# A change to a kernel

A Trainium2 kernel in Tile. Each change is traced through the code before it is run; then its result is given, and at the end why.

## The inputs

From the reference program:

~~~python
D_MODEL = 1024
BATCH = 1
SEQ = 512
DEPTH = 2
GRID_W = 64
CTX_LEN = 256
ROPE_BASE = 10000.0
LN_EPS = 1e-6
RMS_EPS = 1e-6
RET_HEADS = 4
RET_HEAD_DIM = 128
RET_WIDTH = RET_HEADS * RET_HEAD_DIM
RET_CHUNK = 128
MLA_HEADS = 4
MLA_Q_RANK = 384
MLA_KV_RANK = 256
MLA_NOPE = 128
MLA_ROPE = 64
MLA_V = 128
MLA_WIDTH = MLA_HEADS * MLA_V
ATTN_BLOCK = 128
LRU_WIDTH = 512
LRU_BLOCKS = 8
LRU_BLOCK = LRU_WIDTH // LRU_BLOCKS
LRU_C = 8.0
LRU_CONV = 4
SSD_HEADS = 8
SSD_HEAD_DIM = 64
SSD_WIDTH = SSD_HEADS * SSD_HEAD_DIM
SSD_GROUPS = 2
SSD_STATE = 128
SSD_CONV = 4
SSD_CHUNK = 128
SSD_XBC = SSD_WIDTH + 2 * SSD_GROUPS * SSD_STATE
N_BRANCH = 4
BRANCH_WIDTH = 512
D_FF = 2816
FFN_CONV = 3
DEEPNORM_ALPHA = (2 * DEPTH) ** 0.25
DEEPNORM_BETA = (8 * DEPTH) ** -0.25
IN_SPLITS = (N_BRANCH * D_MODEL, RET_WIDTH, RET_WIDTH, RET_WIDTH, RET_WIDTH, MLA_Q_RANK, MLA_KV_RANK, MLA_ROPE, LRU_WIDTH, LRU_WIDTH, SSD_WIDTH, SSD_XBC, 2 * SSD_HEADS)
IN_WIDTH = sum(IN_SPLITS)
~~~

The reference program's inputs, by name, type and shape:

~~~text
x: float32 [1, 512, 1024]
c: float32 [1, 1024]
ctx: float32 [1, 256, 1024]
c_ctx: float32 [1024]
ada_w: float32 [2, 1024, 6144]
ada_b: float32 [2, 6144]
w_in: float32 [2, 1024, 9424]
ret_decay: float32 [2, 2, 4]
ret_gn_w: float32 [2, 512]
ret_gn_b: float32 [2, 512]
mla_q_norm: float32 [2, 384]
mla_w_uq: float32 [2, 384, 768]
mla_kv_norm: float32 [2, 256]
mla_w_ukv: float32 [2, 256, 1024]
lru_conv_w: float32 [2, 4, 512]
lru_conv_b: float32 [2, 512]
lru_gate_w: float32 [2, 2, 2, 8, 64, 64]
lru_gate_b: float32 [2, 2, 2, 512]
lru_lambda: float32 [2, 2, 512]
ssd_conv_w: float32 [2, 4, 1024]
ssd_conv_b: float32 [2, 1024]
ssd_dt_bias: float32 [2, 2, 8]
ssd_a_log: float32 [2, 2, 8]
ssd_d: float32 [2, 8]
ssd_norm_w: float32 [2, 512]
w_branch: float32 [2, 4, 512, 1024]
w_out: float32 [2, 1024, 1024]
ln1_w: float32 [2, 1024]
ln1_b: float32 [2, 1024]
ffn_w_up: float32 [2, 1024, 5632]
ffn_conv_w: float32 [2, 3, 5632]
ffn_conv_b: float32 [2, 5632]
ffn_w_down: float32 [2, 2816, 1024]
ln2_w: float32 [2, 1024]
ln2_b: float32 [2, 1024]
~~~

## The kernel

This version passes the check below. Parts that the changes do not touch are left out, as marked.

~~~python
import numpy as np
import concourse.bass as bass
import concourse.tile as tile
from concourse import mybir
F32 = mybir.dt.float32
F32R = mybir.dt.float32r
AF = mybir.ActivationFunctionType
ALU = mybir.AluOpType
AX = mybir.AxisListType
PSUM = bass.MemoryType.PSUM
DRAM = bass.MemoryType.DRAM
P = 128
D = 1024
DEPTH = 2
SEQ = 512
CTX = 256
T = CTX + SEQ
NT = T // P
D_FF = 2816
NF = D_FF // P
LN_EPS = 1e-6
RMS_EPS = 1e-6
ALPHA = (2 * DEPTH) ** 0.25
RET_SCALE = 128 ** -0.5
MLA_SCALE = 192 ** -0.5
# ... lines 26 to 42 stand in the diff
_PO = {}
_n = 0
for _name, _w in (("gn_w", 4), ("gn_b", 4), ("qn", 3), ("kvn", 2), ("lcw", 16), ("lcb", 4), ("lgb", 16), ("lam", 8), ("scw", 32), ("scb", 8), ("snw", 4), ("fcw", 132), ("fcb", 44)):
    _PO[_name] = (_n, _w)
# ... lines 47 to 55 stand in the diff
    def nm(p):
        uid[0] += 1
        return f"{p}{uid[0]}"
    from contextlib import ExitStack
    with ExitStack() as ctx:
        E = ctx.enter_context
        cp = E(tc.tile_pool(name="cp", bufs=1))
        lp = E(tc.tile_pool(name="lp", bufs=1))
        sm = E(tc.tile_pool(name="sm", bufs=4))
        tp = E(tc.tile_pool(name="tp", bufs=4))
        wp = E(tc.tile_pool(name="wp", bufs=3))
# ... lines 67 to 69 left out
        pg = E(tc.tile_pool(name="pg", bufs=4, space=PSUM))
        pc = E(tc.tile_pool(name="pc", bufs=4, space=PSUM))
        act, dve, pool, pe, sy = nc.scalar, nc.vector, nc.gpsimd, nc.tensor, nc.sync
        def S(dt=F32, w=T):
            return cur[-1].tile([P, w], dt, tag="q" if w == 512 and len(cur) == 2 else "s", name=nm("s"), **({"bufs": N_HALF} if w == 512 and len(cur) == 2 else {}))
        def G():
            return pg.tile([P, 512], F32, tag="g", name=nm("g"))
        def C():
            return pc.tile([P, 512], F32, tag="c", name=nm("c"))
# ... lines 79 to 85 stand in the diff
            if s2 is None:
                dve.tensor_scalar(out=o, in0=a, scalar1=s1, scalar2=None, op0=op0)
            else:
                dve.tensor_scalar(out=o, in0=a, scalar1=s1, scalar2=s2, op0=op0, op1=op1)
        def stt(o, a, s, b, op0, op1):
            dve.scalar_tensor_tensor(out=o, in0=a, scalar=s, in1=b, op0=op0, op1=op1)
        MUL, ADD, SUB, MAX, MIN = ALU.mult, ALU.add, ALU.subtract, ALU.max, ALU.min
        cst = cp.tile([P, NCONST], F32, name="cst")
        sy.dma_start(out=cst, in_=const)
        def K(name):
            o, w = _CO[name]
            return cst[:, o:o + w]
        ident = K("ident")
        cosr = K("cosr").rearrange("p (a o b) -> p a o b", a=4, o=1)
# ... lines 100 to 118 stand in the diff
            if shape is None:
                return hi, lo
            a, b = shape
            return (hi[:, 0:f].rearrange("p (a b) -> p a b", a=a), lo[:, 0:f].rearrange("p (a b) -> p a b", a=a))
        def split(src, hi, lo):
            act.copy(hi, src)
# ... lines 125 to 129 left out
        def fm(wh, wl, nk, x, segs):
            res = []
            for off, n in segs:
                ps = G()
                for k in range(nk):
                    xh, xl = x[k]
                    mm3(ps[:, 0:n], wh[:, k, :], wl[:, k, :], xh[:, off:off + n], xl[:, off:off + n], k == 0, k == nk - 1)
                res.append((ps, off, n))
            return res
        def tm(units, cols, x, pairs):
            ps = {p: G().rearrange("p (a b) -> p a b", a=2) for p in pairs}
            nk_all = sum(n for _, n in units)
            k = 0
            for (wh, wl), n in units:
                for kk in range(n):
                    xh, xl = x[k]
                    for p in pairs:
                        for a in range(2):
                            t0 = (2 * p + a) * P
                            o = ps[p][:, a, 0:cols]
                            sh, sl = xh[:, t0:t0 + P], xl[:, t0:t0 + P]
                            wkh, wkl = wh[:, kk, :], wl[:, kk, :]
                            first = k == 0 and a == 0
                            last = k == nk_all - 1 and a == 1
                            pe.matmul(o, lhsT=sh, rhs=wkh, start=first, stop=False, skip_group_check=True)
                            pe.matmul(o, lhsT=sl, rhs=wkh, start=False, stop=False, skip_group_check=True)
                            pe.matmul(o, lhsT=sh, rhs=wkl, start=False, stop=last, skip_group_check=True)
                    k += 1
            return ps
# ... lines 159 to 174 left out
        sy.dma_start(out=cct, in_=cc)
# ... lines 176 to 178 left out
        sc = cp.tile([P, 8, 4], F32R, name="sc")
        ts(cth, cth, 0.5, MUL)
        sc32 = cth.rearrange("p (a b) -> p a b", a=8)
        act.copy(sc[:, :, 0:2], sc32)
        tt(sc[:, :, 2:4], sc32, sc[:, :, 0:2].bitcast(F32), SUB)
        modc = [cp.tile([P, 4, 2, 8], F32, name=f"modc{l}") for l in range(DEPTH)]
# ... lines 185 to 200 stand in the diff
                    continue
                wh, wl = unit(ada_w[l, b, u], shape=(2, 512))
                for kk in range(2):
# ... lines 204 to 210 stand in the diff
            if vec in MODV:
                for j in range(4):
                    pe.matmul(p2[:, 2 * j:2 * j + 2], lhsT=r5[:, j * P:(j + 1) * P], rhs=sel[0:5, :], start=j == 0, stop=j == 3, skip_group_check=True)
                o = modc[l][:, MODV[vec], :, 4 * half:4 * half + 4]
                i = p2[:, 0:8].rearrange("p (j s) -> p s j", s=2)
                if vec in (1, 4):
                    ts(o, i, 1.0, ADD)
                else:
# ... lines 219 to 225 stand in the diff
            for b in blocks:
                ada_block(l, b)
                yield
        def drain(g, n=10 ** 9):
            for _ in range(n):
                if next(g, "end") == "end":
                    return
        def ln_stats(halves, eps=LN_EPS):
# ... lines 234 to 238 left out
            rs = small(2, "rs")
# ... lines 240 to 242 left out
        def to_hT(l, which, pair, xh, hT):
            strm = 1 if pair == 0 else 0
            t0 = 2 * pair * P
            mc = modc[l]
            for kp in range(4):
                ps = C().rearrange("p (k a b) -> p k a b", k=2, a=2)
                for k2 in range(2):
                    k = 2 * kp + k2
                    for a in range(2):
                        pe.transpose(ps[:, k2, a, :], xh[a][k // 4][:, (k % 4) * P:(k % 4 + 1) * P], ident)
                for k2 in range(2):
                    k = 2 * kp + k2
                    tmp = T256()
                    pk = ps[:, k2, :, :].rearrange("p a b -> p (a b)")
                    if k2:
                        ts(tmp, pk, mc[:, 2 * which + 1, strm, k:k + 1], MUL, mc[:, 2 * which, strm, k:k + 1], ADD)
                    else:
                        act.activation(out=tmp, in_=pk, func=AF.Identity, bias=mc[:, 2 * which, strm, k:k + 1], scale=mc[:, 2 * which + 1, strm, k:k + 1])
                    split(tmp, hT[k][0][:, t0:t0 + 256], hT[k][1][:, t0:t0 + 256])
        def new_hT():
            return [(hp.tile([P, T], F32R, tag="h", name=nm("hh")), hp.tile([P, T], F32R, tag="h", name=nm("hl"))) for _ in range(8)]
        def normalise(halves, dst, on_act=False):
# ... lines 265 to 273 left out
        def load_gate(l, which, s):
            bc = {}
# ... lines 276 to 278 left out
            return bc
        def load_bc(l, which):
            bc = load_gate(l, which, 0)
            for i, n in enumerate("wb"):
                for h in range(2):
                    t = S(w=512)
# ... lines 285 to 305 stand in the diff
                    tt(m[h], m[h], bc["w", h], MUL)
                    tt(m[h], m[h], bc["b", h], ADD)
                    sy.dma_start(out=dst[t][:, 512 * h:512 * (h + 1)], in_=m[h])
                if again:
                    x = [S(w=512), S(w=512)]
                    normalise(m, x, True)
                    xs.append(x)
            return xs
        def pair_of(t, p):
            with tc.high_priority(offset=100):
                hi, lo = T256(F32R, "v"), T256(F32R, "v")
                split(t[:, 2 * p * P:(2 * p + 2) * P], hi, lo)
            return [(hi[:, a * P:(a + 1) * P], lo[:, a * P:(a + 1) * P]) for a in range(2)]
        def tm_whole(w, nk, x, p):
# ... lines 320 to 327 stand in the diff
            return ps
        def tm_wide(units, nk, xsl):
            ps = [[G(), G()] for _ in range(2)]
            for k in range(nk):
                wh, wl = units(k)
                x = xsl(k)
                for a in range(2):
                    xh, xl = x[a]
                    for h in range(2):
                        cs = slice(512 * h, 512 * (h + 1))
# ... lines 338 to 341 left out
        def conv(ps, dst, wcol, bcol, taps):
            left = (taps - 1) // 2
            for p, off, n in ps:
                act.activation(out=dst[:, off:off + n], in_=p[:, 0:n], func=AF.Identity, bias=bcol, scale=wcol(left))
                for k in range(taps):
                    s = k - left
                    if s == 0:
                        continue
                    a, b = max(0, -s), n - max(0, s)
# ... lines 351 to 359 stand in the diff
                return v[:, o + a:o + (w if b is None else b)]
            q["V"] = V
# ... lines 362 to 364 left out
            u = small(16, "z")
# ... lines 366 to 421 stand in the diff
            qp = (1, 2, 0) if full else (1, 2)
            qq, kk, vv, gg = {}, {}, {}, {}
            def project(dst, h, pairs):
                us = [(unit(W(), shape=(4, 256)), 4) for _ in range(2)]
                ps = tm(us, 256, hT, pairs)
# ... lines 427 to 430 left out
            def gate(h):
                wh, wl = unit(W(), shape=(8, 128))
# ... lines 433 to 437 left out
            def core(h):
# ... lines 439 to 485 left out
                for c0, cn in ((2, 4),) + (((0, 2),) if full else ()):
# ... lines 487 to 515 left out
                    cs = slice(c0 * P, (c0 + cn) * P)
                    t = S(w=512)
                    act.activation(out=t[:, 0:cn * P], in_=yT[:, 0:cn * P], func=AF.Identity, bias=q["gn"][:, 4 + h:5 + h], scale=q["gn"][:, h:h + 1])
                    tt(gs[:, cs], gs[:, cs], t[:, 0:cn * P], MUL)
                    split(gs[:, cs], oT[0][:, cs], oT[1][:, cs])
                outs.append(oT)
            both = (1, 2, 0)
# ... lines 523 to 528 stand in the diff
            core(0)
# ... lines 530 to 539 left out
        def mla_proj(q, W, hT, full, lat, kr, dt):
# ... lines 541 to 583 left out
            for name, src, nk, ps_, vn in (("kv", b, 2, (1, 2, 0), "kvn"), ("q", a, 3, qp, "qn")):
                for k in range(nk):
                    hi, lo = S(F32R), S(F32R)
                    lat[name, k] = (hi, lo)
                    for grp in ((1, 2), (0,)):
                        if grp[0] not in ps_:
                            continue
                        ps = C()
                        for i, p in enumerate(grp):
                            for t in range(2):
                                j = 2 * i + t
                                pe.transpose(ps[:, j * P:(j + 1) * P], src[p][:, t, k * P:(k + 1) * P], ident)
                        n = 2 * len(grp) * P
# ... lines 597 to 626 stand in the diff
            segs = [SEG_L] + ([SEG_C] if full else [])
            ql = [lat["q", k] for k in range(3)]
            kl = [lat["kv", k] for k in range(2)]
            qn = []
            for u in range(2):
                wh, wl = unit(WQ(u), 768, shape=(6, 128))
                for j in range(2):
                    t = S()
                    for ps, off, n in fm(wh[:, 3 * j:3 * j + 3, :], wl[:, 3 * j:3 * j + 3, :], 3, ql, segs):
                        act.copy(t[:, off:off + n], ps[:, 0:n])
# ... lines 637 to 689 stand in the diff
                    for gi, t in enumerate(grp):
                        qs = slice(t * P, (t + 1) * P)
                        ksegs = [SEG_L, SEG_C] if t >= 2 else [SEG_C]
                        sps = []
                        mx = small(2, "mx")
# ... lines 695 to 701 stand in the diff
                            tt(mx[:, 0:1], mx[:, 0:1], mx[:, 1:2], MAX)
                        ts(mx[:, 0:1], mx[:, 0:1], -MLA_SCALE, MUL)
                        pr_ = S()
                        sums = small(2, "sums")
                        for i, (ps, off, n) in enumerate(sps):
                            act.activation(out=pr_[:, off:off + n], in_=ps[:, 0:n], func=AF.Exp, bias=mx[:, 0:1], scale=MLA_SCALE, accum_out=sums[:, i:i + 1])
# ... lines 708 to 731 left out
        def lru(q, W, WG, hT, full, outs):
# ... lines 733 to 735 left out
            gm = None
            for f in range(4):
                wh, wl = unit(W(), shape=(8, 128))
# ... lines 739 to 741 left out
                wh, wl = unit(W(), shape=(8, 128))
                gps = fm(wh, wl, 8, hT, ([SEG_C] if full else []) + [SEG_L])
                gg, t = S(), S()
                for p, off, n in gps:
                    act.copy(gg[:, off:off + n], p[:, 0:n])
                act.activation(out=t[:, osl], in_=gg[:, osl], func=AF.Square)
                ts(t[:, osl], t[:, osl], 0.044715, MUL, 1.0, ADD)
                tt(t[:, osl], t[:, osl], gg[:, osl], MUL)
                act.activation(out=t[:, osl], in_=t[:, osl], func=AF.Tanh, scale=GELU_C)
# ... lines 751 to 758 stand in the diff
                    t0, t1, a_, = S(), S(), S()
                    for g, dst in ((0, t0), (1, t1)):
                        i = 4 * (f % 2) + 2 * d + g
                        j = 8 * d + 4 * g + f
                        for off, n in (SEG_C, SEG_L):
                            z = C()
# ... lines 765 to 789 left out
        def ssd(q, W, hT, dt, full, outs):
# ... lines 791 to 797 left out
            tt(x3, dt, q["dtb"].rearrange("p (o x) -> p o x", o=1).to_broadcast([P, 6, 16]), ADD)
            exp_negabs(e, x, 96)
            log1p_of(lgp, e, 96)
            stt(dtt.rearrange("p c x o -> p (c x o)"), x, 0.0, lgp, MAX, ADD)
            dA3 = dA.rearrange("p (c x) -> p c x", c=6)
            tt(dA3, dt2, q["a"].to_broadcast([P, 6, 16]), MUL)
# ... lines 804 to 811 stand in the diff
            cdec = lp.tile([P, 6, 16, 1], F32, tag="cdec", name=nm("cdec"))
            wst = lp.tile([P, 6, 16, 1], F32, tag="wst", name=nm("wst"))
            eac = lp.tile([P, 6, 16, 1], F32, tag="eac", name=nm("eac"))
            w3 = wst.rearrange("p c x o -> p c (x o)")
            tt(w3, ps, ac, SUB)
            act.activation(out=cdec.rearrange("p c x o -> p c (x o)"), in_=ps, func=AF.Exp)
# ... lines 818 to 831 stand in the diff
                def xbc(i, segs):
                    wh, wl = unit(W(), shape=(8, 128))
                    ps = fm(wh, wl, 8, hT, segs)
                    u, t = S(), S()
                    conv(ps, u, lambda k: scw[:, 8 * k + i:8 * k + i + 1], scw[:, 32 + i:33 + i], 4)
                    sl = slice(segs[0][0], T)
# ... lines 838 to 867 left out
                for d, order in ((0, (0, 1, 2, 3, 4, 5)), (1, (1, 0, 5, 4, 3, 2))):
# ... lines 869 to 871 left out
                    for i, c in enumerate(order[:-1]):
# ... lines 873 to 880 left out
                        else:
                            src = sd[c // 3][:, c % 3, :]
# ... lines 883 to 887 left out
                for hl in range(4):
# ... lines 889 to 891 left out
                    gm = []
                    for d in range(2):
                        col = 8 * d + h
                        for s_ in range(2):
                            tt(xd[:, d, 3 * s_:3 * s_ + 3, :], xt[s_][:, :, hc], dtt[:, 3 * s_:3 * s_ + 3, col, :].to_broadcast([P, 3, 64]), MUL)
                        L = S()
# ... lines 898 to 906 stand in the diff
                        act.activation(out=L[:, sl], in_=L[:, sl], func=AF.Exp)
                        tt(L[:, sl], L[:, sl], cb[d].rearrange("p a b -> p (a b)")[:, sl], MUL)
                        gm.append(L3)
                    ps = C()[:, 0:384].rearrange("p (a b) -> p a b", a=6)
# ... lines 911 to 913 left out
                    for s_ in range(2):
                        c0 = max(3 * s_, qch[0])
# ... lines 916 to 993 left out
        def phase(n):
            cur[:] = [None] * (n - 1) + [None]
            cm = tc.tile_pool(name=nm("ph"), bufs=(N_SLOT, N_SLOT_FF)[n - 1], reuse_waits="tile")
# ... lines 997 to 999 left out
        res = [xin[t * P:(t + 1) * P, :] for t in range(NT)]
# ... lines 1001 to 1012 left out
        first = {p: first_pair(p) for p in (1, 2, 0)}
# ... lines 1014 to 1017 left out
        prep = layer_prep(0)
        from itertools import chain
        ada_rest = chain(ada_all(0, (4, 5, 8, 9, 6, 7, 10, 11)), ada_all(1, (2, 3, 0, 1, 4, 5, 8, 9, 6, 7, 10, 11)))
        for l in range(DEPTH):
# ... lines 1022 to 1044 left out
                        credit[0] = min(credit[0], 0.0)
            def queue(b, o, first=False, last=False):
# ... lines 1047 to 1088 stand in the diff
            segs = [SEG_L] + ([SEG_C] if full else [])
            sv = [None] * NF
            def up(i, pieces):
                if sv[i] is None:
                    sv[i] = S()
# ... lines 1094 to 1101 stand in the diff
                            t = S(w=512)
                            act.activation(out=t[:, 0:n], in_=g[:, 0:n], func=AF.Tanh)
                            stt(g[:, 0:n], t[:, 0:n], 1.0, g[:, 0:n], ADD, MUL)
                            gs.append(g)
# ... lines 1106 to 1118 stand in the diff
                hT = new_hT()
            for p in pairs:
                if p == 0:
                    bc.update(load_gate(l, 1, 1))
# ... lines 1123 to 1138 stand in the diff
    def put(name, a):
        o, w = _CO[name]
        c[:a.shape[0], o:o + w] = a
    i = np.arange(P)
    put("ident", np.eye(P, dtype=f))
    for dim, cn, sn in ((128, "cosr", "sinr"), (64, "cosm", "sinm")):
# ... lines 1145 to 1151 left out
    put("posf", np.maximum(d, 0))
    put("posb", np.maximum(-d, 0))
    put("mu", d >= 0)
    put("ml", d <= 0)
# ... lines 1156 to 1161 stand in the diff
    a = {k: np.asarray(v) for k, v in inputs.items()}
    L = DEPTH
# ... lines 1164 to 1184 left out
        pvs.append(np.concatenate([col(g[n]) for n in ("ret_gn_w", "ret_gn_b", "mla_q_norm", "mla_kv_norm", "lru_conv_w", "lru_conv_b", "lru_gate_b", "lru_lambda", "ssd_conv_w", "ssd_conv_b", "ssd_norm_w")] + [col(fcw), col(g["ffn_conv_b"])], 1))
# ... lines 1186 to 1225 left out
        lg = np.zeros((4, 2, 2, P, P), np.float32)
# ... lines 1227 to 1229 left out
        lg = lg.reshape(2, 8, P, P).transpose(0, 2, 1, 3).reshape(2, P, 1024)
# ... lines 1231 to 1258 left out
~~~

## The check

Each version is built for the chip and then run in the instruction-level simulator with its race detector on. The run must end, and the outputs must be finite and agree with the reference within bounds. A version can fail by a data race, a semaphore race, a deadlock, NaN or inf, wrong values, a read of memory that it has not written, or a refusal by the build. The simulator fills memory that was never written with NaN and refuses most reads of bytes that still belong to an earlier tile. Tile gives a tile its slot at its first write; tiles of one tag take their slots in the order in which the code first writes them, while other ready work may be reordered; a deadlock over slots is found when the kernel is built.

## Change 1, to the kernel above

~~~diff
--- before.py
+++ after.py
@@ -26,17 +26,22 @@
 GELU_C = (2.0 / np.pi) ** 0.5
 SEG_C = (0, CTX)
 SEG_L = (CTX, SEQ)
+N_T = 4
+N_O = 4
+N_W = 0
+N_WR = 3
+N_WL = 3
+N_WH = 4
 N_SLOT = 27
 F_RET, F_MLAP, F_MLAU, F_MLAC = 16, 40, 40, 0
 F_SSD0, F_SSDS, F_SSDH, F_SSDI, F_LRU = 0, 10, 10, 10, 10
 N_SLOT_FF = 22
-N_HALF = 10
-N_UP = 3
-O_UP = 500
+N_HALF = 9
+N_EARLY = (6, 6)
 WHOLE = (2, 0)
 _CO = {}
 _n = 0
-for _name, _w in (("ident", 128), ("cosr", 256), ("sinr", 256), ("cosm", 128), ("sinm", 128), ("posf", 128), ("posb", 128), ("mu", 128), ("ml", 128), ("rowf", 128), ("rowb", 128), ("col", 2), ("sel", 2)):
+for _name, _w in (("ident", 128), ("cosr", 256), ("sinr", 256), ("cosm", 128), ("sinm", 128), ("posf", 128), ("posb", 128), ("mu", 128), ("ml", 128), ("rowf", 128), ("rowb", 128), ("col", 2), ("sel", 2), ("two", 16)):
     _CO[_name] = (_n, _w)
     _n += _w
 NCONST = _n
@@ -47,9 +52,6 @@
     _n += _w
 NPV = _n
 NPR = 48
-TCOPT = dict(schedule_with_timeline_sim=False)
-def MARK(nc, name):
-    pass
 def trunk(tc, xin, cc, const, pv, pr, rows, ada_b, ada_w, w_in, w_uq, w_ukv, w_lg, w_br, w_out, w_up, w_dn, out):
     nc = tc.nc
     uid = [0]
@@ -79,7 +81,9 @@
         def small(n, tag="sm", dt=F32):
             return sm.tile([P, n], dt, tag=tag, name=nm(tag))
         def T256(dt=F32, tag="t"):
-            return tp.tile([P, 256], dt, tag=tag, name=nm("t"), bufs=3 if tag == "t" else 4)
+            return tp.tile([P, 256], dt, tag=tag, name=nm("t"), bufs=N_T if tag == "t" else 4)
+        def O():
+            return tp.tile([P, 512], F32, tag="o", name=nm("o"), bufs=N_O)
         def tt(o, a, b, op):
             dve.tensor_tensor(out=o, in0=a, in1=b, op=op)
         def ts(o, a, s1, op0, s2=None, op1=None):
@@ -100,19 +104,24 @@
         sinr = K("sinr").rearrange("p (a o b) -> p a o b", a=4, o=1)
         cosm = K("cosm").rearrange("p (a o b) -> p a o b", a=4, o=1)
         sinm = K("sinm").rearrange("p (a o b) -> p a o b", a=4, o=1)
-        identr = cp.tile([16, 16], F32R, name="identr")
-        act.copy(identr, ident[0:16, 0:16])
+        two = cp.tile([48, 16], F32R, name="two")
+        act.copy(two, K("two")[0:48, :])
         nhalf = cp.tile([P, 16], F32, name="nhalf")
         dve.memset(nhalf, -0.5)
         def rpow(o, a):
             pool.tensor_tensor(out=o, in0=a, in1=nhalf[:, 0:a.shape[-1]], op=ALU.pow)
+        def W4(tag, n, dt=F32R):
+            return wp.tile([P, 1024], dt, tag="w" if N_W else tag, name=nm(tag), bufs=N_W or n)
+        def whole(ap, f=1024):
+            t = W4("wr", N_WR, F32)
+            sy.dma_start(out=t[:, 0:f], in_=ap[:, 0:f])
+            return t
         def unit(ap, f=1024, shape=None):
             with tc.high_priority(offset=100):
-                raw = wp.tile([P, 1024], F32, tag="wr", name=nm("wr"))
-                sy.dma_start(out=raw[:, 0:f], in_=ap[:, 0:f])
-                hi = wp.tile([P, 1024], F32R, tag="wh", name=nm("wh"))
+                raw = whole(ap, f)
+                hi = W4("wh", N_WH)
                 act.copy(hi[:, 0:f], raw[:, 0:f])
-                lo = wp.tile([P, 1024], F32R, tag="wl", name=nm("wl"))
+                lo = W4("wl", N_WL)
                 for c in range(0, f, 512):
                     e = min(f, c + 512)
                     tt(lo[:, c:e], raw[:, c:e], hi[:, c:e].bitcast(F32), SUB)
@@ -185,16 +194,15 @@
         modr = [dp.tile([2, 2, 2, 512], F32, name=f"modr{l}") for l in range(DEPTH)]
         sel = K("sel")
         MODV = {0: 0, 1: 1, 3: 2, 4: 3}
-        def ada_block(l, b, whole=False):
-            r5 = sm.tile([5, 512], F32, tag="row", name=nm("r5"), bufs=2)
-            if whole:
+        def ada_block(l, b, unsplit=False):
+            r5 = O()[0:5, :]
+            if unsplit:
                 dve.memset(r5, 0.0)
             sy.dma_start(out=r5[4:5, :], in_=ada_b[l:l + 1, b * 512:(b + 1) * 512])
             ps = G()
             for u in range(4):
-                if whole:
-                    raw = wp.tile([P, 1024], F32, tag="wr", name=nm("wr"))
-                    sy.dma_start(out=raw, in_=ada_w[l, b, u])
+                if unsplit:
+                    raw = whole(ada_w[l, b, u])
                     for kk in range(2):
                         k = 2 * u + kk
                         pe.matmul(ps[0:2, :], lhsT=sc32[:, k, :], rhs=raw[:, kk * 512:(kk + 1) * 512], start=k == 0, stop=k == 7)
@@ -204,7 +212,7 @@
                     k = 2 * u + kk
                     pe.matmul(ps[0:4, :], lhsT=sc[:, k, :], rhs=wh[:, kk, :], start=k == 0, stop=False)
                     pe.matmul(ps[0:4, :], lhsT=sc[:, k, :], rhs=wl[:, kk, :], start=False, stop=k == 7)
-            nr = 2 if whole else 4
+            nr = 2 if unsplit else 4
             act.copy(r5[0:nr, :], ps[0:nr, :])
             vec, half = b // 2, b % 2
             p2 = C()
@@ -219,7 +227,7 @@
                     dve.tensor_copy(o, i)
             else:
                 pe.matmul(p2[0:2, :], lhsT=sel[0:5, :], rhs=r5, start=True, stop=True)
-                g2 = sm.tile([2, 512], F32, tag="row", name=nm("g2"), bufs=2)
+                g2 = O()[0:2, :]
                 act.activation(out=g2, in_=p2[0:2, :], func=AF.Copy, scale=0.5 if vec == 2 else 1.0)
                 sy.dma_start(out=modr[l][0 if vec == 2 else 1, :, half, :], in_=g2)
         def ada_all(l, blocks):
@@ -285,21 +293,26 @@
                     sy.dma_start(out=t, in_=rows[l, 2 * which + i:2 * which + i + 1, 512 * h:512 * (h + 1)].to_broadcast([P, 512]))
                     bc[n, h] = t
             return bc
-        def post_norm(pair, ps, res, bc, dst, again):
+        def load_res(pair, res):
+            rs = {}
+            for a in range(2):
+                for h in range(2):
+                    r = rs[a, h] = S(w=512)
+                    sy.dma_start(out=r, in_=res[2 * pair + a][:, 512 * h:512 * (h + 1)])
+            return rs
+        def post_norm(pair, ps, rs, bc, dst, again):
             s = 1 if pair == 0 else 0
             o = {}
             with tc.high_priority(offset=600):
                 for a in range(2):
                     for h in range(2):
-                        o[a, h] = tp.tile([P, 512], F32, tag="o", name=nm("o"), bufs=6)
+                        o[a, h] = O()
                         tt(o[a, h], ps[a][h], bc["g", s, h], MUL)
             xs = []
             for a in range(2):
                 t = 2 * pair + a
                 for h in range(2):
-                    r = S(w=512)
-                    sy.dma_start(out=r, in_=res[t][:, 512 * h:512 * (h + 1)])
-                    stt(o[a, h], r, ALPHA, o[a, h], MUL, ADD)
+                    stt(o[a, h], rs[a, h], ALPHA, o[a, h], MUL, ADD)
                 m = [o[a, 0], o[a, 1]]
                 normalise(m, m, True)
                 for h in range(2):
@@ -320,8 +333,7 @@
             ps = [[G(), G()] for _ in range(2)]
             for k in range(nk):
                 with tc.high_priority(offset=100):
-                    raw = wp.tile([P, 1024], F32, tag="wr", name=nm("wr"))
-                    sy.dma_start(out=raw, in_=w(k))
+                    raw = whole(w(k))
                 for a in range(2):
                     for h in range(2):
                         pe.matmul(ps[a][h], lhsT=x[k][:, (2 * p + a) * P:(2 * p + a + 1) * P], rhs=raw[:, 512 * h:512 * (h + 1)], start=k == 0, stop=k == nk - 1)
@@ -351,9 +363,9 @@
                     stt(dst[:, off + a:off + b], p[:, a + s:b + s], wcol(k), dst[:, off + a:off + b], MUL, ADD)
         def layer_prep(l):
             q = {}
-            v = lp.tile([P, NPV], F32, tag="pv", name=nm("pv"))
+            v = lp.tile([P, NPV], F32, tag=f"pv{l}", name=nm("pv"))
             sy.dma_start(out=v, in_=pv[l])
-            r = lp.tile([P, NPR], F32, tag="pr", name=nm("pr"))
+            r = lp.tile([P, NPR], F32, tag=f"pr{l}", name=nm("pr"))
             sy.dma_start(out=r, in_=pr[l:l + 1, :].to_broadcast([P, NPR]))
             def V(name, a=0, b=None):
                 o, w = _PO[name]
@@ -366,56 +378,39 @@
             exp_negabs(u, z, 16)
             lgp = small(16, "z")
             log1p_of(lgp, u, 16)
-            lg = lp.tile([P, 8], F32, tag="lgr", name=nm("lgr"))
+            lg = lp.tile([P, 8], F32, tag=f"lgr{l}", name=nm("lgr"))
             stt(lg, z[:, 0:8], 0.0, lgp[:, 0:8], MIN, SUB)
             spv = small(16, "z")
             ts(spv[:, 0:8], z[:, 8:16], -1.0, MUL, 0.0, MAX)
             tt(spv[:, 0:8], spv[:, 0:8], lgp[:, 8:16], ADD)
-            l4 = lp.tile([P, 16], F32, tag="l4", name=nm("l4"))
+            l4 = lp.tile([P, 16], F32, tag=f"l4{l}", name=nm("l4"))
             ts(l4[:, 0:8], spv[:, 0:8], -4.0, MUL)
             ts(l4[:, 8:16], spv[:, 0:8], 4.0, MUL)
             q["l4"] = l4
-            gb = lp.tile([P, 16], F32, tag="gb", name=nm("gb"))
+            gb = lp.tile([P, 16], F32, tag=f"gb{l}", name=nm("gb"))
             ts(gb, V("lgb"), 0.5, MUL)
             q["gb"] = gb
             q["lg"] = lg
-            gn = lp.tile([P, 8], F32, tag="gn", name=nm("gn"))
+            gn = lp.tile([P, 8], F32, tag=f"gn{l}", name=nm("gn"))
             o = _PO["gn_w"][0]
             ts(gn, v[:, o:o + 8], 0.5, MUL)
             q["gn"] = gn
-            scw = lp.tile([P, 40], F32, tag="scw", name=nm("scw"))
+            scw = lp.tile([P, 40], F32, tag=f"scw{l}", name=nm("scw"))
             o = _PO["scw"][0]
             ts(scw, v[:, o:o + 40], 0.5, MUL)
             q["scw"] = scw
-            fcg = lp.tile([P, 88], F32, tag="fcg", name=nm("fcg"))
+            fcg = lp.tile([P, 88], F32, tag=f"fcg{l}", name=nm("fcg"))
             ts(fcg[:, 0:66], V("fcw", 0, 66), 0.5, MUL)
             ts(fcg[:, 66:88], V("fcb", 0, 22), 0.5, MUL)
             q["fcg"] = fcg
             q["dtb"] = r[:, 8:24]
-            a = lp.tile([P, 1, 16], F32, tag="sa", name=nm("sa"))
+            a = lp.tile([P, 1, 16], F32, tag=f"sa{l}", name=nm("sa"))
             act.activation(out=a[:, 0, :], in_=r[:, 24:40], func=AF.Exp)
             ts(a[:, 0, :], a[:, 0, :], -1.0, MUL)
             q["a"] = a
             q["dskip"] = r[:, 40:48]
             return q
         def retention(q, W, hT, full, outs):
-            lg = q["lg"]
-            dm = S(w=512).rearrange("p (a b) -> p a b", a=4)
-            qd = [S(w=512).rearrange("p (a o b) -> p a o b", a=4, o=1) for _ in range(2)]
-            kd = lp.tile([P, 8], F32, tag="kd", name=nm("kd"))
-            cd = lp.tile([P, 8], F32, tag="cd", name=nm("cd"))
-            for h in range(4):
-                t = T256()
-                act.activation(out=t[:, 0:P], in_=K("posf"), func=AF.Exp, scale=lg[:, h:h + 1])
-                act.activation(out=t[:, P:256], in_=K("posb"), func=AF.Exp, scale=lg[:, 4 + h:5 + h])
-                stt(t[:, 0:P], t[:, 0:P], RET_SCALE, K("mu"), MUL, MUL)
-                stt(t[:, P:256], t[:, P:256], RET_SCALE, K("ml"), MUL, MUL)
-                tt(dm[:, h, :], t[:, 0:P], t[:, P:256], ADD)
-                for d, rn in ((0, "rowf"), (1, "rowb")):
-                    act.activation(out=qd[d][:, h, 0, :], in_=K(rn), func=AF.Exp, scale=lg[:, 4 * d + h:4 * d + h + 1])
-                    act.activation(out=kd[:, 4 * d + h:4 * d + h + 1], in_=K("col")[:, d:d + 1], func=AF.Exp, scale=lg[:, 4 * d + h:4 * d + h + 1])
-            ts(kd, kd, RET_SCALE, MUL)
-            act.activation(out=cd, in_=lg, func=AF.Exp, scale=128.0)
             toks = list(range(NT))
             qch = toks if full else toks[2:]
             V = q["V"]
@@ -523,6 +518,23 @@
             project(qq, 0, qp)
             gate(0)
             gate(1)
+            lg = q["lg"]
+            dm = S(w=512).rearrange("p (a b) -> p a b", a=4)
+            qd = [S(w=512).rearrange("p (a o b) -> p a o b", a=4, o=1) for _ in range(2)]
+            kd = lp.tile([P, 8], F32, tag="kd", name=nm("kd"))
+            cd = lp.tile([P, 8], F32, tag="cd", name=nm("cd"))
+            for h in range(4):
+                t = T256()
+                act.activation(out=t[:, 0:P], in_=K("posf"), func=AF.Exp, scale=lg[:, h:h + 1])
+                act.activation(out=t[:, P:256], in_=K("posb"), func=AF.Exp, scale=lg[:, 4 + h:5 + h])
+                stt(t[:, 0:P], t[:, 0:P], RET_SCALE, K("mu"), MUL, MUL)
+                stt(t[:, P:256], t[:, P:256], RET_SCALE, K("ml"), MUL, MUL)
+                tt(dm[:, h, :], t[:, 0:P], t[:, P:256], ADD)
+                for d, rn in ((0, "rowf"), (1, "rowb")):
+                    act.activation(out=qd[d][:, h, 0, :], in_=K(rn), func=AF.Exp, scale=lg[:, 4 * d + h:4 * d + h + 1])
+                    act.activation(out=kd[:, 4 * d + h:4 * d + h + 1], in_=K("col")[:, d:d + 1], func=AF.Exp, scale=lg[:, 4 * d + h:4 * d + h + 1])
+            ts(kd, kd, RET_SCALE, MUL)
+            act.activation(out=cd, in_=lg, func=AF.Exp, scale=128.0)
             project(kk, 0, both)
             project(vv, 0, both)
             yield 0
@@ -597,30 +609,28 @@
                         o = 2 * grp[0] * P
                         act.activation(out=hi[:, o:o + n], in_=ps[:, 0:n], func=AF.Copy, scale=V(vn, k, k + 1))
                         stt(lo[:, o:o + n], ps[:, 0:n], V(vn, k, k + 1), hi[:, o:o + n].bitcast(F32), MUL, SUB)
-            kA, kB = S(), S()
+            kh, kl = S(F32R), S(F32R)
             for p in (1, 2, 0):
-                z = S(w=512).rearrange("p (a b) -> p a b", a=2)
-                dve.memset(z, 0.0)
                 src = b[p][:, :, 256:320]
+                z = T256()
+                z4 = z.rearrange("p (a d b) -> p a d b", a=2, d=2)
                 if p:
-                    m = T256().rearrange("p (c a b) -> p c a b", c=4, a=2)
+                    m = T256().rearrange("p (c a o b) -> p c a o b", c=4, a=2, o=1)
                     cs, sn = cosm[:, 2 * p - 2:2 * p, 0, :], sinm[:, 2 * p - 2:2 * p, 0, :]
                     x1, x2 = src[:, :, 0:32], src[:, :, 32:64]
-                    tt(m[:, 0], x1, cs, MUL)
-                    tt(m[:, 1], x2, sn, MUL)
-                    tt(m[:, 2], x1, sn, MUL)
-                    tt(m[:, 3], x2, cs, MUL)
-                    tt(z[:, :, 64:96], m[:, 0], m[:, 1], SUB)
-                    tt(z[:, :, 96:128], m[:, 2], m[:, 3], ADD)
+                    for i, (x, y) in enumerate(((x1, cs), (x2, sn), (x1, sn), (x2, cs))):
+                        tt(m[:, i, :, 0, :], x, y, MUL)
+                    m = [m[:, i].to_broadcast([P, 2, 2, 32]) for i in range(4)]
+                    tt(z4[:, :, :, 0:32], m[0], m[1], SUB)
+                    tt(z4[:, :, :, 32:64], m[2], m[3], ADD)
                 else:
-                    dve.tensor_copy(z[:, :, 64:128], src)
+                    dve.tensor_copy(z4, src.rearrange("p a (o b) -> p a o b", o=1).to_broadcast([P, 2, 2, 64]))
                 ps = C()
                 for t in range(2):
-                    pe.transpose(ps[:, t * P:(t + 1) * P], z[:, t, 64:192], ident)
-                    pe.transpose(ps[:, (2 + t) * P:(3 + t) * P], z[:, t, 0:128], ident)
-                act.copy(kA[:, 2 * p * P:(2 * p + 2) * P], ps[:, 0:256])
-                act.copy(kB[:, 2 * p * P:(2 * p + 2) * P], ps[:, 256:512])
-            kr += [kA, kB]
+                    pe.transpose(ps[:, t * P:(t + 1) * P], z[:, t * P:(t + 1) * P], ident)
+                act.copy(kh[:, 2 * p * P:(2 * p + 2) * P], ps[:, 0:256])
+                tt(kl[:, 2 * p * P:(2 * p + 2) * P], ps[:, 0:256], kh[:, 2 * p * P:(2 * p + 2) * P].bitcast(F32), SUB)
+            kr += [kh, kl]
             yield 0
         def mla_core(q, WQ, WK, lat, kr, full, outs):
             qp = (1, 2, 0) if full else (1, 2)
@@ -637,53 +647,57 @@
                     qn.append(t)
             us = [(unit(WQ(2), 768, shape=(3, 256)), 3)]
             ps = tm(us, 256, ql, qp)
-            qr = [S(), S()]
+            qr = [S(F32R) for _ in range(4)]
             for p in qp:
-                x = S(w=512).rearrange("p (a h b) -> p a h b", a=2, h=4)
-                pv_ = ps[p].rearrange("p a (h b) -> p a h b", h=4)
+                x = [S(w=512) for _ in range(2)]
+                x4 = [t.rearrange("p (h d b) -> p h d b", h=4, d=2) for t in x]
+                pv_ = ps[p].rearrange("p a (h o b) -> p a h o b", h=4, o=1)
                 if p:
                     cs = cosm[:, 2 * p - 2:2 * p, :, :].to_broadcast([P, 2, 4, 32])
                     sn = sinm[:, 2 * p - 2:2 * p, :, :].to_broadcast([P, 2, 4, 32])
-                    x1, x2 = pv_[:, :, :, 0:32], pv_[:, :, :, 32:64]
-                    m = T256().rearrange("p (a h b) -> p a h b", a=2, h=4)
-                    m2 = T256().rearrange("p (a h b) -> p a h b", a=2, h=4)
-                    tt(m, x1, cs, MUL)
-                    tt(m2, x2, sn, MUL)
-                    tt(x[:, :, :, 0:32], m, m2, SUB)
-                    m3 = T256().rearrange("p (a h b) -> p a h b", a=2, h=4)
-                    m4 = T256().rearrange("p (a h b) -> p a h b", a=2, h=4)
-                    tt(m3, x1, sn, MUL)
-                    tt(m4, x2, cs, MUL)
-                    tt(x[:, :, :, 32:64], m3, m4, ADD)
+                    x1, x2 = pv_[:, :, :, 0, 0:32], pv_[:, :, :, 0, 32:64]
+                    m = [T256().rearrange("p (a h o b) -> p a h o b", a=2, h=4, o=1) for _ in range(4)]
+                    for t, (xx, y) in zip(m, ((x1, cs), (x2, sn), (x1, sn), (x2, cs))):
+                        tt(t[:, :, :, 0, :], xx, y, MUL)
+                    for t in range(2):
+                        mt = [i[:, t].to_broadcast([P, 4, 2, 32]) for i in m]
+                        tt(x4[t][:, :, :, 0:32], mt[0], mt[1], SUB)
+                        tt(x4[t][:, :, :, 32:64], mt[2], mt[3], ADD)
                 else:
-                    act.copy(x, pv_)
-                xf = x.rearrange("p a h b -> p a (h b)")
-                ps2 = C()
+                    for t in range(2):
+                        act.copy(x4[t], pv_[:, t].to_broadcast([P, 4, 2, 64]))
+                ts_ = slice(2 * p * P, (2 * p + 2) * P)
                 for hp_ in range(2):
-                    for t in range(2):
-                        pe.transpose(ps2[:, (2 * hp_ + t) * P:(2 * hp_ + t + 1) * P], xf[:, t, hp_ * P:(hp_ + 1) * P], ident)
-                for hp_ in range(2):
-                    act.copy(qr[hp_][:, 2 * p * P:(2 * p + 2) * P], ps2[:, hp_ * 256:(hp_ + 1) * 256])
+                    ps2 = C()
+                    for j in range(2):
+                        for t in range(2):
+                            h = 2 * hp_ + j
+                            pe.transpose(ps2[:, (2 * j + t) * P:(2 * j + t + 1) * P], x[t][:, h * P:(h + 1) * P], ident)
+                    for j in range(2):
+                        h = 2 * hp_ + j
+                        act.copy(qr[h][:, ts_], ps2[:, j * 256:(j + 1) * 256])
+                        tt(qr[h][64:P, ts_], ps2[64:P, j * 256:(j + 1) * 256], qr[h][64:P, ts_].bitcast(F32), SUB)
+            yield 1e9
             wkh, wkl = unit(WK(0), shape=(8, 128))
             wvh, wvl = unit(WK(1), shape=(2, 512))
-            vps = {}
             vt = [None] * 4
             kn = [None] * 4
-            for h in range(4):
-                kn[h] = S()
-                for ps, off, n in fm(wkh[:, 2 * h:2 * h + 2, :], wkl[:, 2 * h:2 * h + 2, :], 2, kl, [SEG_L, SEG_C]):
-                    act.copy(kn[h][:, off:off + n], ps[:, 0:n])
-                if h % 2 == 0:
-                    cs = slice(256 * (h // 2), 256 * (h // 2) + 256)
-                    vps = tm([((wvh[:, :, cs], wvl[:, :, cs]), 2)], 256, kl, (1, 2, 0))
-                    for j in range(2):
-                        vt[h + j] = S().rearrange("p (a b) -> p a b", a=6)
-                        for p in range(3):
-                            act.copy(vt[h + j][:, 2 * p:2 * p + 2, :], vps[p][:, :, j * P:(j + 1) * P])
+            def keys(hp_):
+                for h in (2 * hp_, 2 * hp_ + 1):
+                    kn[h] = S()
+                    for ps, off, n in fm(wkh[:, 2 * h:2 * h + 2, :], wkl[:, 2 * h:2 * h + 2, :], 2, kl, [SEG_L, SEG_C]):
+                        act.copy(kn[h][:, off:off + n], ps[:, 0:n])
+                cs = slice(256 * hp_, 256 * hp_ + 256)
+                vps = tm([((wvh[:, :, cs], wvl[:, :, cs]), 2)], 256, kl, (1, 2, 0))
+                for j in range(2):
+                    vt[2 * hp_ + j] = S().rearrange("p (a b) -> p a b", a=6)
+                    for p in range(3):
+                        act.copy(vt[2 * hp_ + j][:, 2 * p:2 * p + 2, :], vps[p][:, :, j * P:(j + 1) * P])
+            keys(0)
             yield F_MLAU
             for h in range(4):
-                k_r = kr[h % 2]
-                q_r = qr[h // 2]
+                if h == 1:
+                    keys(1)
                 oT = (S(F32R), S(F32R))
                 for grp in ((2, 3, 4, 5),) + (((0, 1),) if full else ()):
                     ops = C()
@@ -695,7 +709,8 @@
                         for i, (off, n) in enumerate(ksegs):
                             ps = G()
                             pe.matmul(ps[:, 0:n], lhsT=qn[h][:, qs], rhs=kn[h][:, off:off + n], start=True, stop=False)
-                            pe.matmul(ps[:, 0:n], lhsT=q_r[:, qs], rhs=k_r[:, off:off + n], start=False, stop=True)
+                            pe.matmul(ps[:, 0:n], lhsT=qr[h][:, qs], rhs=kr[0][:, off:off + n], start=False, stop=False)
+                            pe.matmul(ps[:, 0:n], lhsT=qr[h][:, qs], rhs=kr[1][:, off:off + n], start=False, stop=True)
                             dve.tensor_reduce(out=mx[:, i:i + 1], in_=ps[:, 0:n], axis=AX.X, op=MAX)
                             sps.append((ps, off, n))
                         if len(ksegs) == 2:
@@ -751,8 +766,7 @@
                 stt(gg[:, osl], t[:, osl], 1.0, gg[:, osl], ADD, MUL)
                 yield 0
                 if f % 2 == 0:
-                    gm = wp.tile([P, 1024], F32, tag="wr", name=nm("wg"))
-                    sy.dma_start(out=gm, in_=WG(f // 2))
+                    gm = whole(WG(f // 2))
                 g4 = gm.rearrange("p (a b) -> p a b", a=8)
                 hh = []
                 for d in range(2):
@@ -804,8 +818,11 @@
             ps = C()[:, 0:96].rearrange("p (c x) -> p c x", c=6)
             pe.matmul(ps[:, :, 0:8], lhsT=K("mu"), rhs=dA3[:, :, 0:8], start=True, stop=True)
             pe.matmul(ps[:, :, 8:16], lhsT=K("ml"), rhs=dA3[:, :, 8:16], start=True, stop=True)
-            ac = lp.tile([P, 6, 16], F32, tag="ac", name=nm("ac"))
+            ac2 = lp.tile([P, 6, 48], F32, tag="ac", name=nm("ac"))
+            ac = ac2[:, :, 0:16]
+            dve.memset(ac2[:, :, 16:32], 0.0)
             dve.tensor_copy(ac, ps)
+            dve.tensor_copy(ac2[:, :, 32:48], ps)
             ps = C()[:, 0:96].rearrange("p (c x) -> p c x", c=6)
             pe.matmul(ps[:, :, 0:8], lhsT=ident[:, P - 1:P].to_broadcast([P, P]), rhs=ac[:, :, 0:8], start=True, stop=True)
             pe.matmul(ps[:, :, 8:16], lhsT=ident[:, 0:1].to_broadcast([P, P]), rhs=ac[:, :, 8:16], start=True, stop=True)
@@ -818,14 +835,14 @@
             act.activation(out=w3, in_=w3, func=AF.Exp)
             act.activation(out=eac.rearrange("p c x o -> p c (x o)"), in_=ac, func=AF.Exp)
             tt(w3, w3, dt2, MUL)
-            acT = (S(F32R)[0:16, :], S(F32R)[0:16, :])
+            acT = S(F32R)[0:48, :]
             for c0, cn in ((0, 3), (3, 3)):
                 ps = C()
                 for c in range(cn):
-                    pe.transpose(ps[0:16, c * P:(c + 1) * P], ac[:, c0 + c, :], ident)
+                    pe.transpose(ps[0:48, c * P:(c + 1) * P], ac2[:, c0 + c, :], ident)
                 cs = slice(c0 * P, (c0 + cn) * P)
-                act.copy(acT[0][:, cs], ps[0:16, 0:cn * P])
-                tt(acT[1][:, cs], ps[0:16, 0:cn * P], acT[0][:, cs].bitcast(F32), SUB)
+                act.copy(acT[:, cs], ps[0:48, 0:cn * P])
+                tt(acT[32:48, cs], ps[32:48, 0:cn * P], acT[32:48, cs].bitcast(F32), SUB)
             scw = q["scw"]
             ys = []
             for g in range(2):
@@ -898,9 +915,7 @@
                         L3 = L.rearrange("p (a b) -> p a b", a=6)
                         for off, n in [SEG_L] + ([SEG_C] if full else []):
                             ps = C()
-                            lt = identr[:, col:col + 1].to_broadcast([16, P])
-                            pe.matmul(ps[:, 0:n], lhsT=lt, rhs=acT[0][:, off:off + n], start=True, stop=False)
-                            pe.matmul(ps[:, 0:n], lhsT=lt, rhs=acT[1][:, off:off + n], start=False, stop=True)
+                            pe.matmul(ps[:, 0:n], lhsT=two[:, col:col + 1].to_broadcast([48, P]), rhs=acT[:, off:off + n], start=True, stop=True)
                             for c in range(off // P, (off + n) // P):
                                 ts(L3[:, c, :], ps[:, c * P - off:(c + 1) * P - off], ac[:, c, col:col + 1], SUB, 0.0, MIN)
                         sl = slice(qch[0] * P, T)
@@ -1047,42 +1062,51 @@
                 fill.append(merge(WGate(b), WBr(b), hT, o, acc, first, last, full))
             ro, mo, so, lo_, lat, kr = [], [], [], [], {}, []
             dt = lp.tile([P, 6, 16], F32, tag="dt", name=nm("dt"))
-            MARK(nc, f"ret{l}")
             mp = mla_proj(prep, W, hT, full, lat, kr, dt)
             fill.append(mp)
             weave(retention(prep, W, hT, full, ro))
             if mp in fill:
                 fill.remove(mp)
             queue(0, ro, first=True)
-            MARK(nc, f"mlaproj{l}")
             credit[0] = 0.0
             weave(F_MLAP for _ in mp)
-            MARK(nc, f"mlacore{l}")
             weave(mla_core(prep, lambda u: w_uq[l, u], lambda u: w_ukv[l, u], lat, kr, full, mo))
             queue(1, mo)
-            MARK(nc, f"ssd{l}")
             weave(ssd(prep, W, hT, dt, full, so))
             queue(3, so)
-            MARK(nc, f"lru{l}")
             weave(lru(prep, W, lambda u: w_lg[l, u], hT, full, lo_))
             queue(2, lo_, last=True)
-            MARK(nc, f"rest{l}")
             weave(iter([1e9]))
-            MARK(nc, f"wout{l}")
             bc = load_bc(l, 0)
             hT2 = new_hT()
             mid = [None] * NT
+            early = {}
+            def up_part(u, ps, o, off, n, first):
+                wh, wl = unit(w_up[l, u], shape=(8, 128))
+                for k in range(8):
+                    xh, xl = (x[:, off:off + n] for x in hT2[k])
+                    d = ps[:, o:o + n]
+                    pe.matmul(d, lhsT=wh[:, k, :], rhs=xh, start=first and k == 0, stop=False, skip_group_check=True)
+                    pe.matmul(d, lhsT=wh[:, k, :], rhs=xl, start=False, stop=False, skip_group_check=True)
+                    pe.matmul(d, lhsT=wl[:, k, :], rhs=xh, start=False, stop=k == 7, skip_group_check=True)
+            def begin_up():
+                for u in range(N_EARLY[l]):
+                    ps = early[u] = G() if u < 4 else C()
+                    up_part(u, ps, 0, CTX, SEQ if full else 256, True)
             for p in pairs:
                 if p == 0:
                     bc.update(load_gate(l, 0, 1))
                 for a in range(2):
                     mid[2 * p + a] = dp.tile([P, D], F32, name=nm("mid"))
+                rs = load_res(p, res)
                 if p in WHOLE:
                     ps = tm_whole(lambda k: w_out[l, k], 8, acc, p)
                 else:
                     ps = tm_wide(lambda k: unit(w_out[l, k]), 8, lambda k: pair_of(acc[k], p))
-                to_hT(l, 1, p, post_norm(p, ps, res, bc, mid, True), hT2)
-            MARK(nc, f"up{l}")
+                xs = post_norm(p, ps, rs, bc, mid, True)
+                if p == pairs[-1]:
+                    begin_up()
+                to_hT(l, 1, p, xs, hT2)
             ph.__exit__(None, None, None)
             ph = phase(2)
             V = prep["V"]
@@ -1094,8 +1118,16 @@
                 v = sv[i]
                 gs = []
                 for j in range(2):
-                    wh, wl = unit(w_up[l, 2 * i + j], shape=(8, 128))
-                    for p, off, n in fm(wh, wl, 8, hT2, pieces):
+                    u = 2 * i + j
+                    if u in early:
+                        ps = early.pop(u)
+                        if not full:
+                            up_part(u, ps, 256, CTX + 256, 256, False)
+                        res = [(ps, CTX, SEQ)]
+                    else:
+                        wh, wl = unit(w_up[l, u], shape=(8, 128))
+                        res = fm(wh, wl, 8, hT2, pieces)
+                    for p, off, n in res:
                         if j == 0:
                             g = S(w=512)
                             conv([(p, 0, n)], g, lambda k: prep["fcg"][:, 22 * k + i:22 * k + i + 1], prep["fcg"][:, 66 + i:67 + i], 3)
@@ -1106,13 +1138,13 @@
                         else:
                             conv([(p, off, n)], v, lambda k: V("fcw", 66 + 22 * k + i, 67 + 22 * k + i), V("fcb", 22 + i, 23 + i), 3)
                             tt(v[:, off:off + n], gs.pop(0)[:, 0:n], v[:, off:off + n], MUL)
-            n_up = N_UP if full else 0
-            with tc.high_priority(offset=O_UP):
-                for i in range(n_up):
-                    up(i, [SEG_L])
-            for i in range(NF):
+            n_up = N_EARLY[l] // 2
+            for i in range(n_up):
+                up(i, None)
+            for i in range(0 if full else n_up, NF):
                 up(i, [SEG_C] if i < n_up else segs)
-            MARK(nc, f"down{l}")
+            if full:
+                nprep = layer_prep(l + 1)
             bc = load_bc(l, 1)
             new = [None] * NT
             if full:
@@ -1123,16 +1155,16 @@
                 for a in range(2):
                     t = 2 * p + a
                     new[t] = dp.tile([P, D], F32, name=nm("new")) if full else out[(t - 2) * P:(t - 1) * P, :]
+                rs = load_res(p, mid)
                 ps = tm_wide(lambda k: unit(w_dn[l, k]), NF, lambda k: pair_of(sv[k], p))
-                xs = post_norm(p, ps, mid, bc, new, full)
+                xs = post_norm(p, ps, rs, bc, new, full)
                 if full:
                     to_hT(l + 1, 0, p, xs, hT)
             res = new
             ph.__exit__(None, None, None)
-            MARK(nc, "prep")
             if full:
                 ph = phase(1)
-                prep = layer_prep(l + 1)
+                prep = nprep
 def _tables():
     f = np.float32
     c = np.zeros((P, NCONST), f)
@@ -1156,6 +1188,7 @@
     put("rowf", np.repeat((i + 1)[None, :], P, 0))
     put("rowb", np.repeat((P - i)[None, :], P, 0))
     put("col", np.stack([P - 1 - i, i], 1))
+    put("two", np.tile(np.eye(32, 16, dtype=f), (2, 1))[0:48])
     put("sel", np.array([[1, 0], [0, 1], [1, 0], [0, 1], [1, 1]], f))
     return c
 def _pack(inputs):
~~~

### Trace

1. The diff, hunk by hunk.
 - Constants: `N_HALF` 10→9, `N_T`=4, `N_O`=4, `wh` 4 slots, `wr`/`wl` 3, `N_EARLY=(6, 6)`, a const column block `two`; `MARK` and `TCOPT` removed.
 - `T256` tag `t` 3→4; `O()` is tag `o` with 4 slots; tag `row` goes.
 - `two` [48,16] replaces `identr`; `W4`/`whole` wrap the weight tiles.
 - `ada_block` takes `r5`, `g2` from `O()`.
 - `load_res` loads four residual halves before the projection.
 - `layer_prep` tags get a layer suffix; the decay tables of `retention` move after `gate(1)`.
 - MLA rope: keys become `kh`,`kl`, queries four F32R tiles of stacked halves; keys and values are built in two calls.
 - SSD: `ac2` [P,6,48], `acT` one 48-row tile.
 - Up-projection: six units start early, in 4 `g` and 2 `c` banks. `nprep` is made before the down projection.

2. Space, in bytes per partition. `wh` +4096, `t` +1024, `o` −4096, `row` −4096. NPV is 277, so a second `pv` adds 1108; `pr` 192, `lgr` 32, `l4` 64, `gb` 64, `gn` 32, `scw` 160, `fcg` 352, `sa` 64: 2068. `ac` +768, `cst` +64. The sum is −172, before padding of some 32 B units. Phase pool: phase 1 is 27·3072 = 82944; phase 2 was 67584+20480 = 88064 and is 67584+18432 = 86016. The larger phase shrinks by 2048. Space closes.

3. Tag `q`, 9 slots, phase 2. Do 6 bc tiles plus 4 residual tiles, ten in all, lock up? r00, r01, r10 take the last three. r11 waits for r00, freed by `stt(o[a, h], rs[a, h], ALPHA, o[a, h], MUL, ADD)` at (0,0), which needs only `ps`, `bc` and `o`. `tm_wide` needs no `q` tile. Then x00 takes r01's slot, x01 takes r10's after stt(1,0), x10 takes r11's after stt(1,1). The remaining tile, x11, waits while x00, x01, x10 are held. `xh[a][k // 4]` for kp=0,1 reads only x00 and x10, so both release and x11 proceeds; kp=2,3 follow. For p=0 the two new gate tiles take the place of the two of `g,0` in the count; the last read of `g,0` is pair 2's `tt`. Three moving slots suffice.

4. Tag `o`, 4 slots. A pair takes four; the next pair's `tt` waits on the normalised output and its DMA. Those need x slots, which move by step 3. `ada_block` takes `r5` and then at most `g2`, so it also moves. Are its five rows written? Rows 0–3 by `act.copy(r5[0:nr, :], ps[0:nr, :])`, row 4 by the DMA; with `unsplit`, rows 2–3 by the memset. Closed.

5. Early up. For l=0 `begin_up` reads columns 256..767, pairs 1 and 2. `pairs` itself is assigned in lines left out; `qp = (1, 2, 0) if full else (1, 2)` and the p==0 gate update agree with context last. Under that order the columns are written by `to_hT` of the previous two pairs. For l=1 it reads columns 256..511, pair 1, ahead of pair 2's `to_hT`. Banks: `G()` u=0..3 reuse the banks that `tt(o[a, h], ps[a][h], ...)` releases; u=4,5 take two `c` banks, leaving two for `to_hT`, which needs one at a time. No cycle.

6. Does the second half for l=1 accumulate wrongly? The first half issues `start=first and k == 0` on columns 0..255 and clears the whole 2 KiB bank's bits. The second half, columns 256..511, has start False throughout: bits clear, so its first matmul overwrites and the next add. The Trainium skill's PSUM page states this for later groups in disjoint columns. No other start enters that bank, since its tile lives until `conv`. For l=0, the early tile covers 512 columns in one group.

7. Consumption. Full: i=0..2 with `None` take u=0..5 by `early.pop(u)`; then range(0, 22) visits 0..2 with `[SEG_C]`, units not in `early`, writing columns 0..255 of `sv[i]`; i=3..21 do both segments. Last layer: range(3, 22) avoids redoing 0..2. All 22 blocks are covered. The name `res` is local to `up`. Every early bank is freed before the first `fm`.

8. Rope keys. Transposing z gives rows 0–63 k and rows 64–127 k again; `kh` is rounded, `kl` the remainder. z4 is [P,2,2,64], with `m` broadcast [P,2,2,32] from [P,2,1,32]; all 256 columns of z are written. Queries: x[t] is 4·2·64 = 512 columns, head h at h·128. `qr[h]` rows 0–63 hold the rounded q, rows 64–127 first the rounded q, then q minus it. Product with `kh`: qhi·khi + qlo·khi; with `kl`: qhi·klo + qlo·klo. The sum is q·k. The partial-row subtract starts at partition 64 in both inputs and the output, and reads one PSUM tensor. Free patterns have at most three dims. Four `t` slots hold the four `m` tiles.

9. Slots in tag `s` during `mla_core`, full. At the last `qn`: lat 10 + kr 2 + qn 4 + ro 8 = 24 at most. x is written after `tm`, whose matmuls end the use of the six q-latents: 18, plus x 2 and qr 4 = 24, and two more x's give 26 of 27. At `yield 1e9`, 22 are held, five left; the body of `merge` is left out, but the old first yield left 27−24 = 3. In h=0: kr 2, qn 4, qr 4, kv 4, kn 2, vt 2, oT 2, `pr_` 1, `pT` 1 = 22, with ro merged. At `keys(1)` head 0's q and k tiles are released, so it needs no more.

10. `wkh`, `wvh` and their lo tiles stay live until h==1. That leaves two `wh` slots and one `wl`. The 1e9 credit is meant to empty the queued merge first, and an ada unit needs one of each at a time. No wait on `keys(1)` arises in printed lines.

11. SSD. `ac2` columns 0–15, 16–31 (memset) and 32–47 are all written before the transpose. Rows 0–15 of `acT` are rounded, 16–31 zero, 32–47 the remainder. `two` is eye, zeros, eye over 48 rows, so one matmul returns hi+lo for `col`. Start partition 32 is a quadrant edge. `ac` as a slice serves the printed reads.

12. Retention: `dm`, `qd`, `kd`, `cd` are set before `core(0)`. The bodies of `project` and `gate` are partly left out; the names fit use in `core`. The `lp` tiles of `nprep` have their own tags, so they wait for no tile of the current layer, and it takes four `z` tiles of four slots. Whether lines 1231 to 1258 name `TCOPT` is not visible, and no verdict can rest on it.

13. Nothing followed to a failure. The riskiest access is the start=False second half of the early banks in the last layer, closed by the `start=first and k == 0` clear of the whole bank; next is the nine-slot `q` rotation, closed by the `stt` releases. The forecast is that the version passes, with a residual risk in slots around unseen `merge` lines.

Verdict before the run: it passes the check (chance of passing: 83 in 100).

### Result

The version passed the check.

## Why change 1 passed

A near version deadlocked:

~~~text
DeadlockException: Deadlock detected!
Tile s2150_14518 (needed by I-14519, InstDMACopy from kernel.py::300) is waiting for a slot of tag 'q' of pool 'ph1831' (bufs=6); all of that tag's slots are held by s2126_14488, s2127_14490, s2128_14492, s2129_14494, s2130_14496, s2131_14498.
Tile o2382_15644 (needed by I-15645, InstTensorTensor from kernel.py::89) is waiting for a slot of tag 'o' of pool 'tp' (bufs=6); all of that tag's slots are held by o2246_15014, o2247_15016, o2248_15018, o2249_15020, o2380_15640, o2381_15642.
[cut]
~~~

From that version to this one (the hunks that bear on the fault; 10 others are left out):

~~~diff
--- before.py
+++ after.py
@@ -28,12 +28,14 @@
 SEG_L = (CTX, SEQ)
 N_T = 4
-N_O = 6
-N_WL = 6
-N_WH = 5
-N_SLOT = 25
+N_O = 4
+N_W = 0
+N_WR = 3
+N_WL = 3
+N_WH = 4
+N_SLOT = 27
 F_RET, F_MLAP, F_MLAU, F_MLAC = 16, 40, 40, 0
 F_SSD0, F_SSDS, F_SSDH, F_SSDI, F_LRU = 0, 10, 10, 10, 10
 N_SLOT_FF = 22
-N_HALF = 6
+N_HALF = 9
 N_EARLY = (6, 6)
 WHOLE = (2, 0)
~~~

The tightest point is tag `q` in the second phase. `load_bc` writes six half-width tiles: two gate halves, two `w` and two `b`. The `w` and `b` halves stay live until `post_norm` has read them, which comes after the `stt` that needs the residuals from `load_res`. The gate halves need no residual for their read, but pair 2's `tt` reads them again, and that `tt` needs `o` slots. Deciding rule, from the code and the message: residual tiles need slots beyond those six.

The near version had `N_HALF = 6`. The message shows s2126 to s2131 holding all six slots while s2150 waits. The names fit the first down-projection pair of layer 0: six `bc` tiles, sixteen from `new_hT`, two `new` tiles, then the first residual. The second entry closes the cycle. o2246 to o2249 cannot finish `stt(o[a, h], rs[a, h], ALPHA, o[a, h], MUL, ADD)`, so with o2380 and o2381 they fill the six `o` slots and o2382 waits. The `tt` that writes o2382 still has to read a gate half, so the gate halves are not released to s2150 either.

`N_HALF = 9` leaves three moving slots. r00, r01 and r10 land, and the first `stt` frees r00 for r11. The later ones free slots for x00, x01 and x10. `to_hT` at kp 0 and 1 reads only x00 and x10, which frees a slot for x11. With that, four `o` slots are enough. Seven or eight `q` slots: not run.

The trace in hindsight. The forecast was right. Step 3 decided it: six `bc` tiles plus three rotating slots, and the near run shows the block with none. One clause is wrong. Step 9 says "head 0's q and k tiles are released, so it needs no more"; those are three tiles (`qn[0]`, `qr[0]`, `kn[0]`) against four written by `keys(1)`, and `vt[0]` is the fourth. The sum of −172 bytes and the phase sizes recount correctly. Steps 5, 9, 10 and 12 leaned on left-out lines: `pairs`, `merge`, `project`, `gate` and the start of `layer_prep`. The pass settles that no slot deadlock or build refusal arises there; it settles nothing about the chip.

To carry over. When a slot count for a tag is cut, first count the tiles of that tag that stay live until a later consumer runs, then check that at least one slot remains for what that consumer needs, and walk the rotation through the remaining ones.
